# A change to a kernel

A Trainium2 kernel in raw Bass for eight cores. Each change is traced through the code before it is run; then its result is given, and at the end why.

## The inputs

From the reference program:

~~~python
D_MODEL = 1024
BATCH = 8
SEQ = 2048
DEPTH = 2
DEC_BATCH = 128
DEC_SEQ = 1
GM_HEADS = 4
GM_HEAD_DIM = D_MODEL // 8
GM_WIDTH = GM_HEADS * GM_HEAD_DIM
GM_CHUNK = 128
ML_HEADS = 4
ML_HEAD_DIM = D_MODEL // 8
ML_WIDTH = ML_HEADS * ML_HEAD_DIM
ML_CONV = 4
ML_CHUNK = 64
D_MIX = GM_WIDTH + ML_WIDTH
N_IN = 2 * GM_WIDTH + 2 * ML_WIDTH + 2 * ML_HEADS
MEM_TOKENS = 256
XA_HEADS = 4
XA_HEAD_DIM = D_MODEL // XA_HEADS
D_FF = 4 * D_MODEL
EPS = 1e-6
NEG = -1e30
def setup_inputs(seed: int = 0) -> dict:
    key = jax.random.key(seed)
    ks = iter(jax.random.split(key, 48))
    f32 = jnp.float32
    nrm = lambda shape, s: s * jax.random.normal(next(ks), shape, f32)
    gain = lambda shape: 1.0 + nrm(shape, 0.02)
    H, Dh = ML_HEADS, ML_HEAD_DIM
    return {
        "x_prompt": nrm((BATCH, SEQ, D_MODEL), 1.0),
        "x_sample": nrm((DEC_BATCH, DEC_SEQ, D_MODEL), 1.0),
        "mem_prompt": nrm((BATCH, MEM_TOKENS, D_MODEL), 1.0),
        "cache_mem_k": nrm((DEPTH, DEC_BATCH, MEM_TOKENS, XA_HEADS, XA_HEAD_DIM), 1.0),
        "cache_mem_v": nrm((DEPTH, DEC_BATCH, MEM_TOKENS, XA_HEADS, XA_HEAD_DIM), 1.0),
        "state_C": nrm((DEPTH, DEC_BATCH, H, Dh, Dh), 0.1),
        "state_n": nrm((DEPTH, DEC_BATCH, H, Dh), 0.1),
        "state_m": 2.0 + nrm((DEPTH, DEC_BATCH, H), 0.5),
        "state_conv": nrm((DEPTH, DEC_BATCH, ML_CONV - 1, ML_WIDTH), 1.0),
        "norm_mix_g": gain((DEPTH, D_MODEL)),
        "w_in": nrm((DEPTH, D_MODEL, N_IN), D_MODEL ** -0.5),
        "gm_v_norm_g": gain((DEPTH, GM_WIDTH)),
        "gm_ws": nrm((DEPTH, GM_HEADS, GM_CHUNK, GM_CHUNK), GM_CHUNK ** -0.5),
        "gm_bs": 1.0 + nrm((DEPTH, GM_HEADS, GM_CHUNK), 0.1),
        "ml_conv_w": nrm((DEPTH, ML_CONV, ML_WIDTH), 0.5),
        "ml_conv_b": nrm((DEPTH, ML_WIDTH), 0.01),
        "ml_wq": nrm((DEPTH, H, Dh, Dh), Dh ** -0.5),
        "ml_wk": nrm((DEPTH, H, Dh, Dh), Dh ** -0.5),
        "ml_wv": nrm((DEPTH, H, Dh, Dh), Dh ** -0.5),
        "ml_b_i": nrm((DEPTH, H), 0.1),
        "ml_b_f": jnp.linspace(3.0, 6.0, H, dtype=f32)[None, :] + nrm((DEPTH, H), 0.1),
        "ml_out_norm_g": gain((DEPTH, ML_WIDTH)),
        "ml_skip": 1.0 + nrm((DEPTH, ML_WIDTH), 0.1),
        "w_out": nrm((DEPTH, D_MIX, D_MODEL), D_MIX ** -0.5),
        "norm_mem_g": gain((DEPTH, D_MODEL)),
        "w_ck": nrm((DEPTH, D_MODEL, D_MODEL), D_MODEL ** -0.5),
        "w_cv": nrm((DEPTH, D_MODEL, D_MODEL), D_MODEL ** -0.5),
        "norm_xa_g": gain((DEPTH, D_MODEL)),
        "w_cq": nrm((DEPTH, D_MODEL, D_MODEL), D_MODEL ** -0.5),
        "w_co": nrm((DEPTH, D_MODEL, D_MODEL), D_MODEL ** -0.5),
        "norm_ffn_g": gain((DEPTH, D_MODEL)),
        "w_up": nrm((DEPTH, D_MODEL, D_FF), D_MODEL ** -0.5),
        "w_down": nrm((DEPTH, D_FF, D_MODEL), D_FF ** -0.5),
        "norm_f_g": gain((D_MODEL,)),
    }
~~~

## The kernel

This version passes the check below. Parts that the changes do not touch are left out, as marked.

~~~python
import math
from contextlib import ExitStack
import numpy as np
import concourse.bass as bass
import concourse.mybir as mybir
from concourse.bass_utils import run_bass_kernel_spmd
F32 = mybir.dt.float32
BF16 = mybir.dt.bfloat16
AF = mybir.ActivationFunctionType
ALU = mybir.AluOpType
AX = mybir.AxisListType
NCORES = 8
DEPTH = 2
D = 1024
NP = 2048
NS = 16
NT = NP // 128
MEM = 256
NIN = 2056
DFF = 4096
EPS = 1e-6
KS = 128.0 ** -0.5
SC = 1.0 / 16.0
GT = 2
GW = GT * 128
NG = NT // GT
R = NS
IN_SPECS = [
# ... lines 29 to 36 left out
    ("ml_out_norm_g", [DEPTH, 512]), ("ml_skip", [DEPTH, 512]), ("w_out", [DEPTH, D, D]),
    ("norm_mem_g", [DEPTH, D]), ("w_ck", [DEPTH, D, D]), ("w_cv", [DEPTH, D, D]),
    ("norm_xa_g", [DEPTH, D]), ("w_cq", [DEPTH, D, D]), ("w_co", [DEPTH, D, D]),
    ("norm_ffn_g", [DEPTH, D]), ("w_up", [DEPTH, D, DFF]), ("w_down", [DEPTH, DFF, D]),
    ("norm_f_g", [D]),
]
OUT_SPECS = [
    ("y_p", [NP, D]), ("y_s", [NS, D]), ("mk_o", [DEPTH, MEM, D]), ("mv_o", [DEPTH, MEM, D]),
    ("C_p", [DEPTH, 4, 128, 128]), ("n_p", [DEPTH, 4, 128]), ("m_p", [DEPTH, 4]), ("cv_p", [DEPTH, 3, 512]),
    ("C_s", [DEPTH, NS, 4, 128, 128]), ("n_s", [DEPTH, NS, 512]), ("m_s", [DEPTH, NS, 4]),
    ("cv_s", [DEPTH, NS, 3, 512]), ("gv_s", [DEPTH, NS, 512]),
]
RG, RX, RU, RV, RO, RM, RQ, RK, RKT, RE, RVV, RTOT = 0, 1, 3, 5, 7, 9, 11, 13, 15, 17, 18, 20
def merge(a, na, b, nb):
    ia = ib = 0
    while ia < na or ib < nb:
        if ib >= nb or (ia < na and ia * nb <= ib * na):
            next(a)
            ia += 1
        else:
            next(b)
            ib += 1
def lead(order, a, na, b, nb):
    for c in order:
        next(a if c == "a" else b)
    merge(a, na - order.count("a"), b, nb - order.count("b"))
def weave(a, na, b, nb):
    ia = ib = 0
    while ia < na or ib < nb:
        if ib >= nb or (ia < na and ia * nb <= ib * na):
            next(a)
            ia += 1
        else:
            next(b)
            ib += 1
        yield
class Steps:
    def __init__(self, sem, names):
        self.sem = sem
        self.names = {n: i + 1 for i, n in enumerate(names)}
        self.per = len(names)
        self.done = 0
    def at(self, l, name):
        return l * self.per + self.names[name]
    def inc(self, ins, l, name):
        self.done += 1
        assert self.done == self.at(l, name), name
        ins.then_inc(self.sem, 1)
def v4(ap, n=128):
    return ap.rearrange("p (h x) -> p h x", h=4)
def bc4(ap, r, n=128):
    return ap.unsqueeze(2).to_broadcast([r, 4, n])
def build_nc():
    nc = bass.Bass("TRN2", target_bir_lowering=False)
    I = {n: nc.dram_tensor(n, s, F32, kind="ExternalInput").ap() for n, s in IN_SPECS}
    O = {n: nc.dram_tensor(n, s, F32, kind="ExternalOutput").ap() for n, s in OUT_SPECS}
    with ExitStack() as top:
        def sem(name):
            return top.enter_context(nc.semaphore(name))
# ... lines 96 to 98 left out
        def sb(name, shape, dt, where=place):
            nbytes = int(np.prod(shape[1:])) * mybir.dt.size(dt)
            t = nc.alloc_sbuf_tensor_at(name, shape, dt, offset=where[0])
            where[0] += (nbytes + 31) // 32 * 32
            assert where[0] <= end, (name, where[0])
            return t
# ... lines 105 to 110 left out
        onesb = sb("onesb", [1, 128], BF16)
# ... lines 112 to 129 left out
        WsT = sb("WsT", [128, 4, 128], BF16, pl)
        bsr = sb("bsr", [1, 4, 128], BF16, pl)
# ... lines 132 to 136 left out
        hT = sb("hT", [128, 3, 8, GW], BF16, pl)
        uT_at = pl[0]
        uT = sb("uT", [128, 4, GW], BF16, pl)
        vtok = sb("vtok", [128, GT, 512], BF16, pl)
# ... lines 141 to 163 left out
        ST = sb("ST", [128, 4, 128], BF16, pl)
# ... lines 165 to 176 left out
        Gm = sb("G", [4, 4, GW], F32, pl)
# ... lines 178 to 260 left out
        KV = sb("KV", [128, 3, 2, D], F32, pl)
# ... lines 262 to 272 left out
        hqd = nc.dram_tensor("hqd", [DEPTH, R, D], F32, kind="Internal").ap()
# ... lines 274 to 283 left out
        PS = top.enter_context(nc.psum_tensor("PS", [128, 8, 512], F32))
        PT = PS[:, 7, :].bitcast(BF16).rearrange("p (a b x) -> p a b x", a=2, b=4)
        PF = [PS[:, 7 - i, :].bitcast(BF16)[:, 0:512].rearrange("p (b x) -> p b x", b=4) for i in range(2)]
        PSB = PS[:, 3:5, :].rearrange("p a (b x) -> p a b x", b=2)
        PSC = PS[:, 5:7, :].rearrange("p a (b x) -> p a b x", b=2)
        PH = PS[:, 3, :].bitcast(BF16).rearrange("p (a h x) -> p a h x", a=2, h=4)[:, 0]
# ... lines 290 to 302 left out
        s_wsm = sem("wqkv_loaded")
# ... lines 304 to 306 left out
        s_prepv = sem("mixer_prep_dve")
        s_prepp = sem("mixer_prep_pool")
        s_rfull = sem("ring_filled")
        s_rf = [sem("ring_emptied%d" % i) for i in range(2)]
# ... lines 311 to 313 left out
        s_vtok = sem("v_normed")
# ... lines 315 to 349 left out
        SPE = Steps(sem("sample_pe"), ["par", "tr", "qkv", "qT", "dec"]
                    + sum([["qC%d" % i] + ["kv%d" % (i // 2)] * (i % 2 == 0) for i in range(8)], []) + ["ym0", "ym1", "op0", "op1"])
        SACT = Steps(sem("sample_act"), ["uv", "th", "e0", "ln", "e1", "e3", "cxT", "qv", "k",
                                         "ym0", "ym1"])
        SPOOL = Steps(sem("sample_pool"), ["hz", "vr0", "vrs", "hr0", "hrs"])
        SDVE = Steps(sem("sample_dve"), ["mask", "hsum", "num0", "par", "pr0", "pr1", "cv", "cb", "gif", "fab", "ca0", "cab", "xmb", "cask",
# ... lines 356 to 383 left out
        APE = Steps(sem("sattn_pe"), ["hq0", "hq1", "sct", "pt"] + ["av%d" % s for s in range(R)] + ["atT", "co0", "co1"])
        AACT = Steps(sem("sattn_act"), ["hq0", "hq1", "exp", "att", "atT"])
        APOOL = Steps(sem("sattn_pool"), ["attz"])
        ADVE = Steps(sem("sattn_dve"), ["sc%d_%d" % (s, m) for s in range(R) for m in range(2)]
# ... lines 388 to 395 left out
        N_MIX, N_MIXS, N_MEM, N_ATTS, N_ATT, N_FFN, N_PER = 0, 16, 17, 19, 20, 36, 53
        def barrier(e, k):
            e.drain().then_inc(s_bar, 1)
            e.wait_ge(s_bar, 5 * k)
        def nslot(n, rows):
            t = n % N_PER - N_ATT
            return nsta[0:rows, t, :] if 0 <= t < 33 and n < DEPTH * N_PER else nst[0:rows, n % 8, :]
        SQ = list(range(4))
# ... lines 404 to 409 left out
        def sq_at(n):
            t = n % N_PER - N_ATT
            if n >= DEPTH * N_PER or not -1 <= t < 33:
                return n
            return n + 4 if t < 0 else n - 1 if t < 4 else n - t + SQ.index(t)
# ... lines 415 to 429 left out
        def pool_rstd(e, n, rows):
            ns = nslot(n, rows)
            e.wait_ge(s_ss, sq_at(n) + 1)
            e.tensor_scalar(out=ns[:, 1:2], in0=ns[:, 0:1], scalar1=1.0 / D, scalar2=EPS,
                            op0=ALU.mult, op1=ALU.add).then_inc(s_r0, 1)
            e.wait_ge(s_r0, sq_at(n) + 1)
            e.tensor_tensor(out=ns[:, 1:2], in0=ns[:, 1:2], in1=mhalf[0:rows, 0:1],
                            op=ALU.pow).then_inc(s_rs, 1)
        def dve_scale(e, n, xin, rows):
            e.wait_ge(s_rs, sq_at(n) + 1)
            e.scalar_tensor_tensor(out=hn[0:rows, n % 2, :], in0=xin, scalar=nslot(n, rows)[:, 1:2], in1=gbc[0:rows, :],
                                   op0=ALU.mult, op1=ALU.mult).then_inc(s_hn, 1)
        def pe_transpose(e, n, rows, halves=(0, 1)):
            e.wait_ge(s_hn, n + 1)
            for hf in halves:
                if 2 * n + hf > 0:
                    e.wait_ge(s_hT, 2 * n + hf)
                for kk in range(4):
                    k = hf * 4 + kk
                    ins = e.transpose(PT[:, hf, kk, 0:rows], hn[0:rows, n % 2, k * 128:(k + 1) * 128],
                                      identb[0:rows, 0:rows])
                ins.then_inc(s_hnT, 1)
        def act_copy_out(e, n, dst, rows, halves=(0, 1)):
            for hf in halves:
                e.wait_ge(s_hnT, 2 * n + hf + 1)
                e.activation(out=dst[:, hf * 4:(hf + 1) * 4, :], in_=PT[:, hf, :, 0:rows],
                             func=AF.Copy).then_inc(s_hT, 1)
        def ring(G, r):
            last = G % NG == NG - 1
            i = RTOT * G + 2 * (G // NG) + r + (2 if last and r >= RM else 0)
            return i % 2, i // 2, i + 1
        def ring_z(l, q):
            i = RTOT * (NG * l + NG - 1) + 2 * l + RM + q
            return i % 2, i // 2, i + 1
        G0, G1, G2, G3 = [Gm[:, i, :] for i in range(4)]
        def pe_prep(e, l):
            e.wait_ge(s_mixc, 160 * (l + 1))
            e.transpose(PS[:, 2, 0:28], pstage[0:28, :], identf[0:28, 0:28]).then_inc(s_prep, 1)
            e.wait_ge(s_prepp, l + 1)
            for h in range(4):
                ins = e.transpose(PS[:, 3, 128 * h:128 * (h + 1)], wsm[:, h, :], identf[:])
            ins.then_inc(s_prep, 1)
        def pe_mixN(e, l, g, j, halves=(0, 1)):
            pe_transpose(e, l * N_PER + N_MIX + GT * g + j, 128, halves)
        def pe_mixA(e, l, g):
            G = l * NG + g
            p = g % 2
            hx = hT[:, g % 3]
            def fill(r):
                b, k, full = ring(G, r)
                if k > 0:
                    e.wait_ge(s_rf[b], k)
                return PS[:, b, :]
            ps = fill(RG)
            e.wait_ge(s_hT, 2 * (l * N_PER + N_MIX + GT * g + GT))
            for k in range(8):
                if g == 0 and k == 0:
                    e.wait_ge(s_win["g"], 16 * (l + 1))
                for q in range(2):
                    ins = e.matmul(ps[32 * q:32 * q + 4, 0:GW], lhsT=Win[:, k, 2048 + 4 * q:2052 + 4 * q], rhs=hx[:, k, :],
                                   start=k == 0, stop=k == 7)
            ins.then_inc(s_rfull, 1)
            yield
            for r, c0 in ((RX, 1024), (RU, 0)):
                for c in range(2):
                    ps = fill(r + c)
                    if g == 0 and c == 0:
                        e.wait_ge(s_win["x" if r == RX else "u"], 16 * (l + 1))
                    for hh in range(2):
                        o = c0 + (2 * c + hh) * 128
                        for k in range(8):
                            ins = e.matmul(ps[:, hh * GW:(hh + 1) * GW], lhsT=Win[:, k, o:o + 128], rhs=hx[:, k, :],
                                           start=k == 0, stop=k == 7)
                    ins.then_inc(s_rfull, 1)
                    yield
            for j in range(GT):
# ... lines 506 to 508 left out
                for k in range(8):
                    ins = e.matmul(ps, lhsT=hx[:, k, j * 128:(j + 1) * 128], rhs=Win[:, k, 512:1024],
                                   start=k == 0, stop=k == 7)
                ins.then_inc(s_rfull, 1)
                yield
            for c in range(2):
# ... lines 515 to 517 left out
                for hh in range(2):
                    o = 1536 + (2 * c + hh) * 128
                    for k in range(8):
                        ins = e.matmul(ps[:, hh * GW:(hh + 1) * GW], lhsT=Win[:, k, o:o + 128], rhs=hx[:, k, :],
                                       start=k == 0, stop=k == 7)
                ins.then_inc(s_rfull, 1)
                if g == NG - 1:
                    pe_transpose(e, l * N_PER + N_MIXS, R, (c,))
                yield
            for j in range(GT):
                if g == NG - 1 and j == 1:
                    pe_smp_in(e, l)
                yield
            for c in range(2):
                ps = fill(RM + c)
                if c == 0:
                    e.wait_ge(s_vtok, GT * (G + 1))
                    if g == 0:
                        e.wait_ge(s_wsm, 64 * (l + 1))
                        e.wait_ge(s_prepv, 2 * (l + 1))
                e.matmul(ps, lhsT=onesb[0:1, 0:128], rhs=bsr[0:1, 2 * c:2 * c + 2, :].unsqueeze(2).to_broadcast([1, 2, GT, 128]),
                         start=True, stop=False)
                for hh in range(2):
                    h = 2 * c + hh
                    for j in range(GT):
                        o = hh * GW + j * 128
                        ins = e.matmul(ps[:, o:o + 128], lhsT=vtok[:, j, h * 128:(h + 1) * 128], rhs=WsT[:, h, :],
                                       start=False, stop=hh == 1 and j == GT - 1)
                ins.then_inc(s_rfull, 1)
                yield
            for r, w in ((RQ, wq), (RK, wk)):
                for c in range(2):
                    ps = fill(r + c)
                    e.wait_ge(s_ca, 2 * G + c + 1)
                    for hh in range(2):
                        h = 2 * c + hh
                        ins = e.matmul(ps[:, hh * GW:(hh + 1) * GW], lhsT=w[:, h, :], rhs=caT[p][:, h, :], start=True, stop=True)
                    ins.then_inc(s_rfull, 1)
                    yield
            for j in range(GT):
                sl = slice(j * 128, (j + 1) * 128)
                ps = fill(RKT + j)
                for h in range(4):
                    ins = e.matmul(ps[:, h * 128:(h + 1) * 128], lhsT=caT[p][:, h, sl], rhs=wk[:, h, :], start=True, stop=True)
                ins.then_inc(s_rfull, 1)
                if g + 1 < NG and j == 1:
                    pe_mixN(e, l, g + 1, 0, (0,))
                yield
            ps = fill(RE)
            e.wait_ge(s_g, 9 * (G + 1))
            for q, Gq in enumerate((G1, G0)):
                for j in range(GT):
                    o = q * 8 + j * 4
                    e.transpose(ps[:, o:o + 4], Gq[0:4, j * 128:(j + 1) * 128], identf[0:4, 0:4])
            e.matmul(ps[:, 16:24], lhsT=onesf[0:4, :], rhs=Gd[:, :, :].rearrange("p h j -> p (h j)"), start=True, stop=True)
            for j in range(GT):
                ins = e.transpose(ps[:, 24 + j * 4:28 + j * 4], G3[0:4, j * 128:(j + 1) * 128], identf[0:4, 0:4])
            ins.then_inc(s_rfull, 1)
            if g + 1 < NG:
                pe_mixN(e, l, g + 1, 0, (1,))
            yield
            for j in range(GT):
# ... lines 580 to 582 left out
                for h in range(4):
                    ins = e.matmul(ps[:, h * 128:(h + 1) * 128], lhsT=xmb[:, h, sl], rhs=wv[:, h, :], start=True, stop=True)
                ins.then_inc(s_rfull, 1)
                if g + 1 < NG:
                    pe_mixN(e, l, g + 1, 1, (j,))
                yield
        def pe_mixB(e, l, g):
            G = l * NG + g
            p = g % 2
            def scores(j):
                sl = slice(j * 128, (j + 1) * 128)
                b, k, full = ring(G, RKT + j)
                e.wait_ge(s_rf[b], k + 1)
                for h in range(4):
                    ins = e.matmul(PS[:, 2, h * 128:(h + 1) * 128], lhsT=kT[p][:, h, sl], rhs=qT[p][:, h, sl],
                                   start=True, stop=True)
                ins.then_inc(s_S, 1)
            scores(0)
            for j in range(GT):
                T = GT * G + j
# ... lines 603 to 650 left out
        def pe_mix_end(e, l):
            for cc in range(4):
                ins = e.transpose(PS[0:3, 2, cc * 128:(cc + 1) * 128], xmT[:, cc, GW:GW + 3], identf[:])
            ins.then_inc(s_mend, 1)
            e.wait_ge(s_mendv, 3 * l + 1)
            e.matmul(PS[:, 3, 0:4], lhsT=onesf[0:4, :], rhs=Gd[:, :, 0], start=True, stop=True).then_inc(s_mend, 1)
            e.wait_ge(s_mendv, 3 * l + 3)
            e.transpose(PS[0:4, 4, 0:128], nflat[:].rearrange("p a b -> p (a b)"), identf[:]).then_inc(s_mend, 1)
        def act_mixN(e, l, g, j, halves=(0, 1)):
            n = l * N_PER + N_MIX + GT * g + j
            act_copy_out(e, n, hT[:, g % 3, :, j * 128:(j + 1) * 128], 128, halves)
        def act_mixsq(e, l, g, j):
            if l == 0:
                e.wait_ge(s_x[g], 16)
            act_sumsq(e, l * N_PER + N_MIX + GT * g + j, xP[:, GT * g + j, :], 128)
        def act_mixA(e, l, g):
            G = l * NG + g
            p = g % 2
            def full(r):
                b, k, n = ring(G, r)
                e.wait_ge(s_rfull, n)
                return PS[:, b, :]
            def freed(r):
                return s_rf[ring(G, r)[0]]
            def conv_tanh(c):
                e.wait_ge(s_cv, 12 * G + 6 * c + 6)
                e.activation(out=tht[:, 2 * c:2 * c + 2, :], in_=cacc[:, 2 * c:2 * c + 2, :], func=AF.Tanh).then_inc(s_th, 1)
            ps = full(RG)
            e.activation(out=Gm[:, 0, :], in_=ps[0:4, 0:GW], func=AF.Identity, bias=bif[:, 0:1])
            e.activation(out=Gm[:, 1, :], in_=ps[32:36, 0:GW], func=AF.Identity, bias=bif[:, 1:2]).then_inc(freed(RG), 1)
            yield
            for c in range(2):
# ... lines 683 to 686 left out
                for hh in range(2):
                    cc = 2 * c + hh
                    ins = e.activation(out=cacc[:, cc, :], in_=ps[:, hh * GW:(hh + 1) * GW], func=AF.Identity,
                                       scale=pcol[:, 12 + cc:13 + cc], bias=pcol[:, 16 + cc:17 + cc])
                ins.then_inc(freed(RX + c), 1)
                yield
            for c in range(2):
                ps = full(RU + c)
                e.activation(out=uT[:, 2 * c:2 * c + 2, :], in_=ps.rearrange("p (a x) -> p a x", a=2),
                             func=AF.Gelu_apprx_tanh).then_inc(freed(RU + c), 1)
                if g + 1 < NG:
                    act_mixsq(e, l, g + 1, c)
# ... lines 699 to 703 left out
            for j in range(GT):
                ps = full(RV + j)
                b, k, _ = ring(G, RV + j)
                e.activation(out=vg[:, j, :], in_=ps, func=AF.Gelu_apprx_tanh).then_inc(s_rf[b], 1)
                e.wait_ge(s_rf[b], k + 1)
                e.activation(out=vtok[:, j, :], in_=vg[:, j, :], func=AF.Square,
                             accum_out=vst[:, j, 0:1]).then_inc(s_vss, 1)
                yield
            for c in range(2):
                conv_tanh(c)
                ps = full(RO + c)
                e.activation(out=sigo[p][:, 2 * c:2 * c + 2, :], in_=ps.rearrange("p (a x) -> p a x", a=2), func=AF.Tanh,
                             scale=0.5).then_inc(freed(RO + c), 1)
                if g == NG - 1:
                    if c == 0:
                        e.wait_ge(SPOOL.sem, SPOOL.at(l, "hz"))
                    act_copy_out(e, l * N_PER + N_MIXS, hTs[:, :, 0:R], R, (c,))
                yield
            for j in range(GT):
                if g == NG - 1 and j == 1:
                    act_smp_in(e, l)
                yield
            for c in range(2):
                if c == 1:
                    e.wait_ge(s_g, 9 * G + 1)
                    e.activation(out=G2, in_=G2, func=AF.Exp, scale=-1.0).then_inc(s_ga, 1)
                    e.wait_ge(s_ga, 2 * G + 1)
                    e.activation(out=G2, in_=G2, func=AF.Ln, bias=1.0).then_inc(s_ga, 1)
                yield
            for r, dst, scl in ((RQ, qT, 1.0), (RK, kT, KS)):
                for c in range(2):
                    ps = full(r + c)
                    e.activation(out=dst[p][:, 2 * c:2 * c + 2, :], in_=ps.rearrange("p (a x) -> p a x", a=2), func=AF.Copy,
                                 scale=scl).then_inc(freed(r + c), 1)
                    yield
            for j in range(GT):
                ps = full(RKT + j)
                e.activation(out=Ktok[p][:, j, :], in_=ps, func=AF.Copy, scale=KS).then_inc(freed(RKT + j), 1)
                if g + 1 < NG and j == 1:
                    if g >= 2:
                        e.wait_ge(s_op, 4 * (G - 1))
                    act_mixN(e, l, g + 1, 0, (0,))
                yield
            ps = full(RE)
            e.activation(out=Em[:, p, 0:3, :], in_=ps[:, 0:24].rearrange("p (q x) -> p q x", q=3), func=AF.Exp)
            e.activation(out=Em[:, p, 3, :], in_=ps[:, 24:32], func=AF.Exp, scale=-1.0).then_inc(freed(RE), 1)
            if g + 1 < NG:
                act_mixN(e, l, g + 1, 0, (1,))
            yield
            for j in range(GT):
                if g + 1 < NG:
                    act_mixN(e, l, g + 1, 1, (j,))
                yield
        def act_mixB(e, l, g):
            G = l * NG + g
            for j in range(GT):
                T = GT * G + j
# ... lines 761 to 774 left out
        def act_mix_end(e, l):
            e.wait_ge(s_mend, 3 * l + 1)
            e.activation(out=mend[0:3, :], in_=PS[0:3, 2, :], func=AF.Copy).then_inc(s_mends, 1)
            e.wait_ge(s_mend, 3 * l + 2)
            e.activation(out=emf[:].rearrange("p a b -> p (a b)"), in_=PS[:, 3, 0:4], func=AF.Exp,
                         scale=-1.0).then_inc(s_mends, 1)
            e.wait_ge(s_mend, 3 * l + 3)
            e.activation(out=nend[0:4, :], in_=PS[0:4, 4, 0:128], func=AF.Copy).then_inc(s_mends, 1)
        def dve_prep(e, l):
            e.wait_ge(s_gbc, 16 * (4 * l + 1))
            e.wait_ge(s_prep, 2 * l + 1)
            e.tensor_scalar(out=pcol[:, 24:28], in0=PS[:, 2, 24:28], scalar1=0.5 * 128.0 ** 0.5, scalar2=None, op0=ALU.mult)
            e.tensor_scalar(out=pcol[:, 0:24], in0=PS[:, 2, 0:24], scalar1=0.5, scalar2=None, op0=ALU.mult).then_inc(s_prepv, 1)
            e.wait_ge(s_prep, 2 * l + 2)
            e.tensor_copy(out=WsT[:], in_=PS[:, 3, :].rearrange("p (h t) -> p h t", h=4)).then_inc(s_prepv, 1)
            e.wait_ge(s_prepv, 2 * (l + 1))
        def dve_mixN(e, l, g, j):
            dve_scale(e, l * N_PER + N_MIX + GT * g + j, xP[:, GT * g + j, :], 128)
        def dve_mixA(e, l, g):
            G = l * NG + g
            p = g % 2
            def full(r):
                b, k, n = ring(G, r)
                e.wait_ge(s_rfull, n)
                return PS[:, b, :]
            def emptied(r):
                b, k, _ = ring(G, r)
                e.wait_ge(s_rf[b], k + 1)
            def conv(c):
                for jj in range(3):
                    for cc in (2 * c, 2 * c + 1):
                        acc = cacc[:, cc, :]
                        if jj > 0:
                            e.wait_ge(s_cv, 12 * G + 6 * c + 2 * jj - 1 + cc % 2)
                        e.scalar_tensor_tensor(out=acc, in0=xmT[:, cc, jj:jj + GW], scalar=pcol[:, jj * 4 + cc:jj * 4 + cc + 1],
                                               in1=acc, op0=ALU.mult, op1=ALU.add).then_inc(s_cv, 1)
            def act(c):
                e.wait_ge(s_th, 2 * G + c + 1)
                e.scalar_tensor_tensor(out=caT[p][:, 2 * c:2 * c + 2, :], in0=tht[:, 2 * c:2 * c + 2, :], scalar=1.0,
                                       in1=cacc[:, 2 * c:2 * c + 2, :], op0=ALU.add, op1=ALU.mult).then_inc(s_ca, 1)
            def vnorm(j):
                e.wait_ge(s_vrs, GT * G + j + 1)
                e.scalar_tensor_tensor(out=vtok[:, j, :], in0=vg[:, j, :], scalar=vst[:, j, 1:2], in1=gvbc[:],
                                       op0=ALU.mult, op1=ALU.mult).then_inc(s_vtok, 1)
            yield
            yield
# ... lines 821 to 827 left out
            conv(1)
            yield
            for j in range(GT):
                if g == NG - 1 and j == 0:
                    dve_scale(e, l * N_PER + N_MIXS, xS[:, :], R)
                yield
            for j in range(GT):
                vnorm(j)
                yield
            for c in range(2):
                act(c)
                yield
            for c in range(2):
                ps = full(RM + c)
                e.tensor_tensor(out=hT[:, g % 3, 2 * c:2 * c + 2, :], in0=ps.rearrange("p (a x) -> p a x", a=2),
                                in1=uT[:, 2 * c:2 * c + 2, :], op=ALU.mult).then_inc(s_rf[ring(G, RM + c)[0]], 1)
                yield
            e.wait_ge(s_ga, 2 * G + 2)
            e.scalar_tensor_tensor(out=G1, in0=G1, scalar=0.0, in1=G2, op0=ALU.min, op1=ALU.subtract).then_inc(s_g, 1)
            e.wait_ge(s_g, 9 * G + 2)
            for j in range(GT):
                sl = slice(j * 128, (j + 1) * 128)
                e.tensor_tensor_scan(out=G2[:, sl], data0=G1[:, sl], data1=onesf[0:4, :], initial=0.0,
                                     op0=ALU.add, op1=ALU.min).then_inc(s_g, 1)
            yield
            e.tensor_tensor_scan(out=G3, data0=G1, data1=G0, initial=mc[:, 0:1] if g > 0 else 0.0,
                                 op0=ALU.add, op1=ALU.max).then_inc(s_g, 1)
            yield
            e.wait_ge(s_g, 9 * G + 5)
            e.tensor_copy(out=mc[:, 0:1], in_=G3[:, GW - 1:GW]).then_inc(s_g, 1)
            e.tensor_tensor(out=G1, in0=G2, in1=G3, op=ALU.subtract).then_inc(s_g, 1)
            yield
            e.tensor_tensor(out=G0, in0=G0, in1=G2, op=ALU.subtract).then_inc(s_g, 1)
            e.tensor_tensor(out=Gd[:], in0=G2[:, 127:GW:128].unsqueeze(1).to_broadcast([4, 4, GT]),
                            in1=identf[0:4, 0:4].unsqueeze(2).to_broadcast([4, 4, GT]), op=ALU.mult).then_inc(s_g, 1)
            yield
            for j in range(GT):
                if g + 1 < NG:
                    dve_mixN(e, l, g + 1, j)
                yield
            yield
            for j in range(GT):
                if j == 0:
                    emptied(RE)
                w = Em[:, p, 1, 4 * j:4 * j + 4].rearrange("p (a b) -> p a b", a=2)
                e.tensor_copy(out=cV[:, p, j, :, :, 128], in_=w)
                ps = full(RVV + j)
                e.tensor_tensor(out=cV[:, p, j, :, :, 0:128], in0=ps.rearrange("p (a b x) -> p a b x", a=2, b=2),
                                in1=w.unsqueeze(3).to_broadcast([128, 2, 2, 128]),
                                op=ALU.mult).then_inc(s_rf[ring(G, RVV + j)[0]], 1)
                yield
        def dve_mixB(e, l, g):
            G = l * NG + g
            p = g % 2
            for j in range(GT):
                T = GT * G + j
                sl = slice(j * 128, (j + 1) * 128)
                def sm(i):
                    return small[:, j, i, :, :]
# ... lines 887 to 890 left out
                e.tensor_tensor(out=ST[:], in0=PS[:, 2, :].rearrange("p (h t) -> p h t", h=4),
                                in1=maskst[:, :].unsqueeze(1).to_broadcast([128, 4, 128]), op=ALU.mult).then_inc(s_ST, 1)
                yield
                e.wait_ge(s_num, T + 1)
# ... lines 895 to 911 left out
                e.tensor_tensor(out=hct[:, j, :].rearrange("p (a b x) -> p a b x", a=2, b=2), in0=PSB[:, :, :, 0:128],
                                in1=sm(3).unsqueeze(3).to_broadcast([128, 2, 2, 128]), op=ALU.mult).then_inc(s_hct, 1)
                yield
                e.wait_ge(s_hcT, T + 1)
# ... lines 916 to 933 left out
        def dve_mix_end(e, l):
            e.wait_ge(s_cst, NT * (l + 1))
            e.tensor_tensor(out=Gd[:, :, 0], in0=G3[:, GW - 1:GW].to_broadcast([4, 4]), in1=identf[0:4, 0:4],
                            op=ALU.mult).then_inc(s_mendv, 1)
            e.wait_ge(s_mends, 3 * l + 2)
            e.tensor_tensor(out=Ctmp[:], in0=Cst[:], in1=emf[:].unsqueeze(3).to_broadcast([128, 2, 2, 129]),
                            op=ALU.mult).then_inc(s_mendv, 1)
            e.wait_ge(s_mendv, 3 * l + 2)
            e.tensor_copy(out=nflat[:], in_=Ctmp[:, :, :, 128]).then_inc(s_mendv, 1)
        def pool_const(e):
# ... lines 944 to 947 left out
            e.memset(onesf[:], 1.0).then_inc(s_const, 1)
            e.memset(onesb[:], 1.0).then_inc(s_const, 1)
            e.wait_ge(s_const, 3)
            e.affine_select(out=maskst[:], in_=onesf[:], pattern=[[1, 128]], compare_op=ALU.is_ge, fill=0.0, base=0,
# ... lines 952 to 960 left out
        def pool_mix_loads(e, l):
            def win(c, c0, c1):
                e.dma_start(out=Win[:, :, c0:c1], in_=I["w_in"][l][:, c0:c1].rearrange("(k p) n -> p k n", p=128)).then_inc(
                    s_win[c], 16)
# ... lines 965 to 968 left out
            win("o", 1536, 2048)
            e.dma_start(out=wq[:], in_=I["ml_wq"][l].rearrange("h d e -> d h e")).then_inc(s_wsm, 16)
            e.dma_start(out=wk[:], in_=I["ml_wk"][l].rearrange("h d e -> d h e")).then_inc(s_wsm, 16)
            e.dma_start(out=wv[:], in_=I["ml_wv"][l].rearrange("h d e -> d h e")).then_inc(s_wsm, 16)
            e.dma_start(out=bsr[:], in_=I["gm_bs"][l].rearrange("(o h) t -> o h t", o=1)).then_inc(s_wsm, 16)
            e.dma_start(out=Wout[:], in_=I["w_out"][l].rearrange("(k p) n -> p k n", p=128)).then_inc(s_wout, 16)
            e.wait_ge(s_mixc, 160 * (l + 1))
            e.affine_select(out=wsm[:], in_=wsm[:], pattern=[[0, 4], [-1, 128]], compare_op=ALU.is_ge, fill=0.0, base=0,
                            channel_multiplier=1).then_inc(s_prepp, 1)
        def pool_prep(e, l):
            if l == 0:
                pool_mix_loads(e, l)
            e.memset(Cst[:], 0.0).then_inc(s_cset, 1)
            e.memset(Cbf[:], 0.0).then_inc(s_cset, 1)
        def pool_mixA(e, l, g):
            G = l * NG + g
# ... lines 985 to 995 left out
            b, k, _ = ring(G, RX + 1)
            e.wait_ge(s_rf[b], k + 1)
            e.tensor_copy(out=xmb[:, :, :], in_=xmT[:, :, 3:GW + 3]).then_inc(s_xmb, 1)
            yield
# ... lines 1000 to 1025 left out
        def pool_mixB(e, l, g):
            G = l * NG + g
            for j in range(GT):
                T = GT * G + j
# ... lines 1030 to 1045 left out
            def row(out, in_, **kw):
                e.dma_start(out=out, in_=in_, **kw).then_inc(s_mixc, 16)
# ... lines 1048 to 1057 left out
        def sp_mix_end(e, l):
            e.wait_ge(s_mends, 3 * l + 1)
            e.dma_start(out=O["cv_p"][l], in_=mend[0:3, :]).then_inc(s_mst, 16)
            e.dma_start(out=O["m_p"][l].rearrange("(p o) -> p o", o=1), in_=G3[0:4, GW - 1:GW]).then_inc(s_mst, 16)
            e.wait_ge(s_mendv, 3 * l + 2)
            e.dma_start(out=O["C_p"][l].rearrange("(a b) k v -> k a b v", a=2), in_=Ctmp[:, :, :, 0:128]).then_inc(s_mst, 16)
            e.wait_ge(s_mends, 3 * l + 3)
            e.dma_start(out=O["n_p"][l], in_=nend[0:4, :]).then_inc(s_mst, 16)
        NSMP = 15
        KVB = (2, 3, 5, 6)
        def hs(t, h, n=32):
            return t[32 * h:32 * h + n]
        def pe_smp_in(e, l):
            e.wait_ge(s_hT, 2 * (l * N_PER + N_MIXS) + 2)
            for q in range(2):
                b, n, full = ring_z(l, q)
                e.wait_ge(s_rf[b], n)
                for i, c0 in enumerate(((0, 512), (1024, 1536))[q]):
                    for k in range(8):
                        for h in range(4):
                            ins = e.matmul(PS[32 * h:32 * h + 32, b, i * 128:(i + 1) * 128], lhsT=hTs[:, k, :],
                                           rhs=Win[:, k, c0 + h * 128:c0 + (h + 1) * 128], start=k == 0, stop=k == 7)
                if q == 0:
                    for k in range(8):
                        for h in range(4):
                            ins = e.matmul(PS[32 * h:32 * h + 32, b, 256:258], lhsT=hTs[:, k, :],
                                           rhs=Win[:, k, 2048 + h:2056:4], start=k == 0, stop=k == 7)
                ins.then_inc(s_rfull, 1)
        def act_smp_in(e, l):
            b, n, full = ring_z(l, 0)
            e.wait_ge(s_rfull, full)
            SACT.inc(e.activation(out=uvs[:], in_=PS[:, b, 0:256].rearrange("p (a x) -> p a x", a=2),
                                  func=AF.Gelu_apprx_tanh), l, "uv")
            e.activation(out=zg[:], in_=PS[:, b, 256:258], func=AF.Copy).then_inc(s_rf[b], 1)
            b, n, full = ring_z(l, 1)
            e.wait_ge(s_rfull, full)
            e.activation(out=xms[:], in_=PS[:, b, 0:128], func=AF.Copy)
            e.activation(out=os_[:], in_=PS[:, b, 128:256], func=AF.Tanh, scale=0.5).then_inc(s_rf[b], 1)
            e.wait_ge(SACT.sem, SACT.at(l, "uv"))
            e.activation(out=zj[:], in_=uvs[:, 1, :], func=AF.Square, accum_out=gs[:, 0:1])
        def pool_ckv(e, l):
            e.wait_ge(s_rfull, ring_z(l, 1)[2])
            for w, name, s_w in ((Wck, "w_ck", s_wck), (Wcv, "w_cv", s_wcv)):
                e.dma_start(out=w[:], in_=I[name][l].rearrange("(k p) n -> p k n", p=128)).then_inc(s_w, 16)
# ... lines 1102 to 1189 left out
            def after(name):
                e.wait_ge(SDVE.sem, SDVE.at(l, name))
            def act(name):
                e.wait_ge(SACT.sem, SACT.at(l, name))
            def pe(name):
                e.wait_ge(SPE.sem, SPE.at(l, name))
            def tt(name, out, in0, in1, op):
                SDVE.inc(e.tensor_tensor(out=out, in0=in0, in1=in1, op=op), l, name)
            def ts(name, out, in0, s, op):
                SDVE.inc(e.tensor_scalar(out=out, in0=in0, scalar1=s, scalar2=None, op0=op), l, name)
            def stt(name, out, in0, s, in1, op0, op1, **kw):
                SDVE.inc(e.scalar_tensor_tensor(out=out, in0=in0, scalar=s, in1=in1, op0=op0, op1=op1, **kw), l, name)
            def g(i):
                return gs[:, i:i + 1]
            def wvmask(j):
                tt("wvm%d" % j, wvm[:], wv_s[:].unsqueeze(1).to_broadcast([128, 4, 128]),
                   mask32[:, 4 * j:4 * j + 4].unsqueeze(2).to_broadcast([128, 4, 128]), ALU.mult)
# ... lines 1207 to 1338 left out
        def pool_smp_rows(e, l):
            G = l * NG + NG - 1
            e.wait_ge(s_rfull, ring(G, RVV + 1)[2])
            e.wait_ge(s_op, 4 * G)
            e.memset(cs[:], 0.0).then_inc(s_szero, 1)
            e.memset(n0[:], 0.0).then_inc(s_szero, 1)
            e.memset(m0[:], 0.0).then_inc(s_szero, 1)
        def c_load(e, l, i):
            e.dma_start(out=C0t[i % 4], in_=I["sC"][l, 2 * i:2 * i + 2].rearrange("s h k v -> k s h v")).then_inc(s_c0[i % 4], 16)
        def sp_smp_rows(e, l):
            def row(out, in_, **kw):
                e.dma_start(out=out, in_=in_, **kw).then_inc(s_sld, 16)
            G = l * NG + NG - 1
            e.wait_ge(s_hn, l * N_PER + N_MIXS + 1)
            e.dma_start(out=gbc[:], in_=I["norm_mem_g"][l].partition_broadcast(128)).then_inc(s_gbc, 16)
            b, k, _ = ring(G, RM + 1)
            e.wait_ge(s_rf[b], k + 1)
            e.dma_start(out=memt[:], in_=I["mem"].rearrange("(t p) d -> p t d", p=128)).then_inc(s_mem, 16)
            e.wait_ge(s_ca, 2 * (G + 1))
# ... lines 1358 to 1371 left out
            def out(o, i, **kw):
                e.dma_start(out=o, in_=i, **kw).then_inc(s_sst, 16)
# ... lines 1374 to 1398 left out
        def pe_memn(e, l):
            for mt in range(2):
                pe_transpose(e, l * N_PER + N_MEM + mt, 128)
                yield
        def act_memn(e, l):
            n = l * N_PER + N_MEM
            e.wait_ge(s_mem, 16 * (l + 1))
            for mt in range(2):
                act_sumsq(e, n + mt, memt[:, mt, :], 128)
            e.wait_ge(s_op, 4 * (l * NG + NG - 1))
            for mt in range(2):
                act_copy_out(e, n + mt, mnT[:, :, mt * 128:(mt + 1) * 128], 128)
                yield
        def dve_memn(e, l):
            e.wait_ge(s_gbc, 16 * (4 * l + 2))
            for mt in range(2):
                dve_scale(e, l * N_PER + N_MEM + mt, memt[:, mt, :], 128)
                yield
        def pool_memn(e, l):
            for mt in range(2):
                pool_rstd(e, l * N_PER + N_MEM + mt, 128)
                yield
        NMK = 36
        def pe_memkv(e, l):
            i = NMK * l
            def fill():
                b, k = i % 2, i // 2
                if k > 0:
                    e.wait_ge(s_mev[b], k)
                return PS[:, b, :]
# ... lines 1429 to 1502 left out
        def dve_memkv(e, l):
            for q in range(NMK):
                i = NMK * l + q
                oi = 8 * l + q
                if q == 0:
                    e.wait_ge(s_mst, 64 * (l + 1))
                if q < 8:
                    mt, hf = (q % 4) // 2, q % 2
                    e.wait_ge(s_mev[i % 2], i // 2 + 1)
                    e.tensor_copy(out=(mkb if q < 4 else mvb)[:, mt, hf * 512:(hf + 1) * 512], in_=kvo[oi % 3][:]).then_inc(s_mkvb, 1)
                yield
        SB = (0, 1, 2)
        NATT, NATS = 98, 87
        def pe_att(e, l):
            n = l * N_PER + N_ATT
            def score(t, hp):
                u = 2 * (16 * l + t) + hp
                if hp == 0:
                    e.wait_ge(s_hT, 2 * (n + t + 1))
                if u >= 3:
                    e.wait_ge(s_ex, 2 * (u - 2))
                for k in range(8):
                    ins = e.matmul(PS[:, SB[u % 3], :], lhsT=hxT[:, t % 2, k, :], rhs=Aw[:, k, hp * 512:(hp + 1) * 512],
                                   start=k == 0, stop=k == 7)
                ins.then_inc(s_sc, 1)
            def turn(t):
                T = 16 * l + t
                e.wait_ge(s_pn, 2 * T + 2)
                if T > 0:
                    e.wait_ge(s_pTe, T)
                dst = PS[:, 3, :].bitcast(BF16)
                for h in range(4):
                    for mt in range(2):
                        o = (2 * h + mt) * 128
                        ins = e.transpose(dst[:, o:o + 128], Pn[:, t % 2, h, mt * 128:(mt + 1) * 128], identb[:])
                ins.then_inc(s_pTf, 1)
            def out(t, hf):
                T = 16 * l + t
# ... lines 1541 to 1643 left out
        def act_att(e, l):
            n = l * N_PER + N_ATT
            def square(t):
                act_sumsq(e, n + t, xP[:, t, :], 128)
            def spread(t, halves=(0, 1)):
                if t >= 2:
                    e.wait_ge(s_sc, 2 * (16 * l + t - 1))
                act_copy_out(e, n + t, hxT[:, t % 2], 128, halves)
            def exp(t, hp):
                u = 2 * (16 * l + t) + hp
                e.wait_ge(s_nm, u + 1)
                for hh in range(2):
                    e.activation(out=Pun[:, hp, hh, :], in_=PS[:, SB[u % 3], hh * MEM:(hh + 1) * MEM], func=AF.Exp,
                                 bias=sms[:, u % 4, 0, hh:hh + 1], accum_out=sms[:, u % 4, 1, hh:hh + 1]).then_inc(s_ex, 1)
            spread(0)
            yield
            for t in range(18):
# ... lines 1661 to 1669 left out
                if t <= 16:
                    if t > 0:
                        T = 16 * l + t - 1
# ... lines 1673 to 1695 left out
        def act_att_end(e, l):
            e.wait_ge(ADVE.sem, ADVE.at(l, "co1"))
            act_sumsq(e, l * N_PER + N_FFN + 16, xS[:, :], R)
# ... lines 1699 to 1725 left out
        def dve_att(e, l):
            n = l * N_PER + N_ATT
            def scale(t):
                e.wait_ge(s_hnT, 2 * (n + t - 1))
                dve_scale(e, n + t, xP[:, t, :], 128)
            def peak(t, hp):
                u = 2 * (16 * l + t) + hp
                e.wait_ge(s_sc, u + 1)
                e.tensor_reduce(out=sms[:, u % 4, 0, :], in_=PS[:, SB[u % 3], :].rearrange("p (a m) -> p a m", a=2),
                                axis=AX.X, op=ALU.max, negate=True).then_inc(s_nm, 1)
            def share(t, hp):
                u = 2 * (16 * l + t) + hp
                e.wait_ge(s_ex, 2 * u + 2)
                e.reciprocal(out=sms[:, u % 4, 2, :], in_=sms[:, u % 4, 1, :]).then_inc(s_rc, 1)
                e.wait_ge(s_rc, u + 1)
                if hp == 0 and t >= 2:
                    e.wait_ge(s_pTf, 16 * l + t - 1)
                for hh in range(2):
                    ins = e.tensor_scalar(out=Pn[:, t % 2, 2 * hp + hh, :], in0=Pun[:, hp, hh, :],
                                          scalar1=sms[:, u % 4, 2, hh:hh + 1], scalar2=None, op0=ALU.mult)
                ins.then_inc(s_pn, 1)
            def add(t, hf):
                e.wait_ge(s_of, 2 * (16 * l + t) + hf + 1)
                xv = xP[:, t, hf * 512:(hf + 1) * 512]
                e.tensor_tensor(out=xv, in0=PS[:, 5 + hf, :], in1=xv, op=ALU.add).then_inc(s_oa, 1)
# ... lines 1751 to 1777 left out
            def after(name):
                e.wait_ge(ADVE.sem, ADVE.at(l, name))
# ... lines 1780 to 1818 left out
        def pool_att(e, l):
            APOOL.inc(e.memset(att_s[:], 0.0), l, "attz")
            for t in SQ[4:-1]:
                pool_rstd(e, l * N_PER + N_ATT + t, 128 if t < 32 else R)
                if t == 15:
                    e.wait_ge(APE.sem, APE.at(l, "hq1"))
                    for c in range(2):
                        load_up(e, l, c)
        def kv_load(e, l, t):
            q = 2 * R * l + t
            e.dma_start(out=KV[:, q % 3], in_=I["ck" if t < R else "cv"][l, t % R].rearrange("(t p) d -> p t d", p=128)).then_inc(
                s_kv[q % 3], 16)
# ... lines 1831 to 1847 left out
        FB = ((0, 416), (416, 832), (832, 1248), (1248, 1664), (1664, NP + R))
        FUP, FDN = 20, 34
        def ffn_rows(j):
            return 128 if j < NT else R
        def ffn_x(j):
            return xP[:, j, :] if j < NT else xS[:, :]
        def up_index(l, c):
            return 4 * (2 * FUP + FDN) * l + (2 * FUP + FDN) * (c // 2) + FUP * (c % 2)
        def slot_value(l, c):
            return 16 * (l * (3, 3, 2)[c % 3] + c // 3 + 1)
# ... lines 1858 to 1870 left out
        def act_ffn_copy(e, l, j):
            n = l * N_PER + N_FFN + j
            rows = ffn_rows(j)
            for hf in range(2):
                e.wait_ge(s_hnT, 2 * n + hf + 1)
                e.activation(out=hfT[:, hf * 4:(hf + 1) * 4, j * 128:j * 128 + rows], in_=PF[hf][:, :, 0:rows],
                             func=AF.Copy).then_inc(s_hT, 1)
        def pe_ffn(e, l):
            n = l * N_PER + N_FFN
            def fill(i):
                if i >= 6:
                    e.wait_ge(s_ff[i % 6], i // 6)
                return PS[:, i % 6, :]
# ... lines 1884 to 1937 left out
        def add_index(l, fq, j):
            return up_index(l, 2 * fq) + 2 * FUP + 2 * j + 1
        def act_final(e, t):
            n = DEPTH * N_PER + t
            rows = ffn_rows(t)
            i = add_index(DEPTH - 1, 3, t)
            e.wait_ge(s_ff[i % 6], i // 6 + 1)
            if t >= 2:
                e.wait_ge(s_yo, t - 1)
            e.activation(out=hn[0:rows, n % 2, :], in_=ffn_x(t), func=AF.Square,
                         accum_out=nst[0:rows, n % 8, 0:1]).then_inc(s_ss, 1)
        def dve_ffn_scale(e, l, j):
            n = l * N_PER + N_FFN
            e.wait_ge(s_hnT, 2 * (n + j - 1))
            dve_scale(e, n + j, ffn_x(j), ffn_rows(j))
# ... lines 1953 to 1970 left out
        def dve_final(e, t):
            n = DEPTH * N_PER + t
            rows = ffn_rows(t)
            if t == 0:
                e.wait_ge(s_gbc, 16 * (4 * DEPTH + 1))
            e.wait_ge(s_rs, n + 1)
            if t >= 2:
                e.wait_ge(s_yst[t % 2], 16 * (t // 2))
            e.scalar_tensor_tensor(out=yo[0:rows, t % 2, :], in0=ffn_x(t), scalar=nst[0:rows, n % 8, 1:2], in1=gbc[0:rows, :],
                                   op0=ALU.mult, op1=ALU.mult).then_inc(s_yo, 1)
        def load_up(e, l, c):
            e.dma_start(out=Wup[:, c % 3], in_=I["w_up"][l][:, c * 512:(c + 1) * 512].rearrange(
                "(k p) n -> p k n", p=128)).then_inc(s_wup[c % 3], 16)
        def pool_ffn(e, l):
            n = l * N_PER + N_FFN
            def load_dn(c):
                e.dma_start(out=Wdn[c % 3][:], in_=I["w_down"][l][c * 512:(c + 1) * 512, :].rearrange(
                    "(k p) n -> p k n", p=128)).then_inc(s_wdn[c % 3], 16)
# ... lines 1989 to 2181 left out
            def _(e):
                pe_program(e)
            @block.scalar
            def _(e):
                act_program(e)
            @block.vector
            def _(e):
                dve_program(e)
            @block.gpsimd
            def _(e):
                pool_program(e)
            @block.sync
            def _(e):
                sp_program(e)
    return nc
_NC_CACHE = {}
# ... lines 2198 to 2241 left out
~~~

## The check

Each version is built for the chip and then run in the instruction-level simulator with its race detector on. The run must end, and the outputs must be finite and agree with the reference within bounds. A version can fail by a data race, a semaphore race, a deadlock, NaN or inf, wrong values, a read of memory that it has not written, or a refusal by the build. The simulator fills memory that was never written with NaN and refuses most reads of bytes that still belong to an earlier tile.

## Change 1, to the kernel above

~~~diff
--- before.py
+++ after.py
@@ -46,7 +46,7 @@
     ("C_s", [DEPTH, NS, 4, 128, 128]), ("n_s", [DEPTH, NS, 512]), ("m_s", [DEPTH, NS, 4]),
     ("cv_s", [DEPTH, NS, 3, 512]), ("gv_s", [DEPTH, NS, 512]),
 ]
-RG, RX, RU, RV, RO, RM, RQ, RK, RKT, RE, RVV, RTOT = 0, 1, 3, 5, 7, 9, 11, 13, 15, 17, 18, 20
+RG, RX, RU, RV, RO, RQ, RK, RKT, RM, RE, RVV, RTOT = 0, 1, 3, 5, 7, 9, 11, 13, 15, 17, 18, 20
 def merge(a, na, b, nb):
     ia = ib = 0
     while ia < na or ib < nb:
@@ -456,10 +456,10 @@
                              func=AF.Copy).then_inc(s_hT, 1)
         def ring(G, r):
             last = G % NG == NG - 1
-            i = RTOT * G + 2 * (G // NG) + r + (2 if last and r >= RM else 0)
+            i = RTOT * G + 2 * (G // NG) + r + (2 if last and r >= RQ else 0)
             return i % 2, i // 2, i + 1
         def ring_z(l, q):
-            i = RTOT * (NG * l + NG - 1) + 2 * l + RM + q
+            i = RTOT * (NG * l + NG - 1) + 2 * l + RQ + q
             return i % 2, i // 2, i + 1
         G0, G1, G2, G3 = [Gm[:, i, :] for i in range(4)]
         def pe_prep(e, l):
@@ -528,23 +528,6 @@
                 if g == NG - 1 and j == 1:
                     pe_smp_in(e, l)
                 yield
-            for c in range(2):
-                ps = fill(RM + c)
-                if c == 0:
-                    e.wait_ge(s_vtok, GT * (G + 1))
-                    if g == 0:
-                        e.wait_ge(s_wsm, 64 * (l + 1))
-                        e.wait_ge(s_prepv, 2 * (l + 1))
-                e.matmul(ps, lhsT=onesb[0:1, 0:128], rhs=bsr[0:1, 2 * c:2 * c + 2, :].unsqueeze(2).to_broadcast([1, 2, GT, 128]),
-                         start=True, stop=False)
-                for hh in range(2):
-                    h = 2 * c + hh
-                    for j in range(GT):
-                        o = hh * GW + j * 128
-                        ins = e.matmul(ps[:, o:o + 128], lhsT=vtok[:, j, h * 128:(h + 1) * 128], rhs=WsT[:, h, :],
-                                       start=False, stop=hh == 1 and j == GT - 1)
-                ins.then_inc(s_rfull, 1)
-                yield
             for r, w in ((RQ, wq), (RK, wk)):
                 for c in range(2):
                     ps = fill(r + c)
@@ -562,6 +545,23 @@
                 ins.then_inc(s_rfull, 1)
                 if g + 1 < NG and j == 1:
                     pe_mixN(e, l, g + 1, 0, (0,))
+                yield
+            for c in range(2):
+                ps = fill(RM + c)
+                if c == 0:
+                    e.wait_ge(s_vtok, GT * (G + 1))
+                    if g == 0:
+                        e.wait_ge(s_wsm, 64 * (l + 1))
+                        e.wait_ge(s_prepv, 2 * (l + 1))
+                e.matmul(ps, lhsT=onesb[0:1, 0:128], rhs=bsr[0:1, 2 * c:2 * c + 2, :].unsqueeze(2).to_broadcast([1, 2, GT, 128]),
+                         start=True, stop=False)
+                for hh in range(2):
+                    h = 2 * c + hh
+                    for j in range(GT):
+                        o = hh * GW + j * 128
+                        ins = e.matmul(ps[:, o:o + 128], lhsT=vtok[:, j, h * 128:(h + 1) * 128], rhs=WsT[:, h, :],
+                                       start=False, stop=hh == 1 and j == GT - 1)
+                ins.then_inc(s_rfull, 1)
                 yield
             ps = fill(RE)
             e.wait_ge(s_g, 9 * (G + 1))
@@ -720,11 +720,9 @@
                     act_copy_out(e, l * N_PER + N_MIXS, hTs[:, :, 0:R], R, (c,))
                 yield
             for j in range(GT):
-                if g == NG - 1 and j == 1:
-                    act_smp_in(e, l)
-                yield
-            for c in range(2):
-                if c == 1:
+                if j == 1:
+                    if g == NG - 1:
+                        act_smp_in(e, l)
                     e.wait_ge(s_g, 9 * G + 1)
                     e.activation(out=G2, in_=G2, func=AF.Exp, scale=-1.0).then_inc(s_ga, 1)
                     e.wait_ge(s_ga, 2 * G + 1)
@@ -743,6 +741,8 @@
                     if g >= 2:
                         e.wait_ge(s_op, 4 * (G - 1))
                     act_mixN(e, l, g + 1, 0, (0,))
+                yield
+            for c in range(2):
                 yield
             ps = full(RE)
             e.activation(out=Em[:, p, 0:3, :], in_=ps[:, 0:24].rearrange("p (q x) -> p q x", q=3), func=AF.Exp)
@@ -837,11 +837,6 @@
             for c in range(2):
                 act(c)
                 yield
-            for c in range(2):
-                ps = full(RM + c)
-                e.tensor_tensor(out=hT[:, g % 3, 2 * c:2 * c + 2, :], in0=ps.rearrange("p (a x) -> p a x", a=2),
-                                in1=uT[:, 2 * c:2 * c + 2, :], op=ALU.mult).then_inc(s_rf[ring(G, RM + c)[0]], 1)
-                yield
             e.wait_ge(s_ga, 2 * G + 2)
             e.scalar_tensor_tensor(out=G1, in0=G1, scalar=0.0, in1=G2, op0=ALU.min, op1=ALU.subtract).then_inc(s_g, 1)
             e.wait_ge(s_g, 9 * G + 2)
@@ -864,6 +859,11 @@
             for j in range(GT):
                 if g + 1 < NG:
                     dve_mixN(e, l, g + 1, j)
+                yield
+            for c in range(2):
+                ps = full(RM + c)
+                e.tensor_tensor(out=hT[:, g % 3, 2 * c:2 * c + 2, :], in0=ps.rearrange("p (a x) -> p a x", a=2),
+                                in1=uT[:, 2 * c:2 * c + 2, :], op=ALU.mult).then_inc(s_rf[ring(G, RM + c)[0]], 1)
                 yield
             yield
             for j in range(GT):
~~~

### Trace

1. Hunks in order.
 - Constants: the ring order becomes RQ 9, RK 11, RKT 13, RM 15, with RE 17 and RVV 18 unchanged.
 - `ring` and `ring_z`: the two sample fills of the last group now sit before RQ instead of before RM. This touches banks 0 and 1, `s_rf` and `s_rfull`.
 - `pe_mixA`: the RM block (`bsr`, `vtok`, `WsT`) leaves its place before RQ, together with the waits on `s_vtok`, `s_wsm` and `s_prepv`, and returns after RKT.
 - `act_mixA`: the softplus pair on `G2` (`s_g`, `s_ga`) moves one slot earlier. The two empty slots move after RKT.
 - `dve_mixA`: the gating product (`hT`, `uT`, RM bank) moves after `dve_mixN`.

2. Ring arithmetic. For G=0, RO+1 is index 8, RQ 9 and 10, RK 11 and 12, RKT 13 and 14, RM 15 and 16, RE 17. For the last group of layer 0, G=7: `ring_z(0,0)` = 140+9 = 149, `ring_z(0,1)` = 150, RQ = 140+9+2 = 151, RM = 157, RVV+1 = 161. For G=8, RG = 160+2 = 162. No gap or repeat. The PE fills in that order: the RO slots, `pe_smp_in` at j==1, RQ, RK, RKT, RM, RE. Closed.

3. Do different engines' `s_rf` increments get out of order? Bank 1 for G=0 runs 13 (ACT), 15 (DVE), 17 (ACT), 19 (DVE). `fill` waits `e.wait_ge(s_rf[b], k)` before each refill, so each eviction precedes the next fill on its bank and hence the next increment. Closed.

4. Can the moved DVE product deadlock? DVE now does the gate scans, then `dve_mixN`, then waits for RM. PE reaches RM after RKT and `pe_mixN(e, l, g + 1, 0, (0,))`, which waits `s_hn`, incremented by `dve_mixN` before DVE waits for RM. ACT copies that half at its own RKT step. RE waits `s_g` 9(G+1), all incremented before DVE's RM wait. RE (17) also needs RM's bank 1 freed, and DVE does that after `vtok` work already issued. No cycle appears.

5. The ACT move: `e.wait_ge(s_g, 9 * G + 1)` comes one slot earlier. The writer of that first count is in omitted lines. The printed DVE increments are the second through ninth, and the second waits on `s_ga`, as before. No ACT work that could feed it lies between the old and new places except the yields. Nothing visible fails.

6. Is `hT` or `uT` disturbed by the later product? The product writes `hT[:, g % 3, 0:4]`, while `act_mixN` for g+1 writes `(g+1) % 3`. PE reads of `hx` come in earlier fills, and RM's `s_rfull` follows them, since matmuls complete in program order. `memt` loading waits for `ring(G, RM + 1)` emptied, which follows the renumbering and still means that the last `uT` read is done. Closed.

7. Who orders the weights read by RQ and RK? `wq`, `wk`, `wv` and `bsr` are filled by four Pool DMAs, each `.then_inc(s_wsm, 16)`. The PE waited `e.wait_ge(s_wsm, 64 * (l + 1))` at g == 0 in the RM block, ahead of RQ. In the new order the g=0 sequence is `ps = fill(RQ)`, `e.wait_ge(s_ca, 2 * G + c + 1)`, then `e.matmul(..., lhsT=w[:, h, :], ...)` with `w` = `wq`. The `s_wsm` wait now follows RQ, RK and RKT, six fills too late.

8. Does another wait carry the ordering? `s_ca` comes from DVE `act(c)`, which depends on `s_th`, `s_cv` and `pcol`. None of those printed depends on `s_wsm`. `s_prepp` in `pe_prep` comes from Pool's `affine_select` on `wsm`; it is issued after the `wq` DMA but waits only for `s_mixc`, so it says nothing of that DMA's landing. `s_win` covers the `Win` columns, whose DMAs precede `wq` on the same queue. The Trainium skill's DMA page states that two DMAs through one engine are not ordered and that only the full completion count means the data landed. The omitted lines 506 to 508 and 515 to 517 stand in the RV and RO blocks; `pe_program` is not shown. No printed line closes this.

9. Consequence. For l=0, g=0 the PE reads `wq` and `wk` with no order against the DMA writes to them. Whether values also go wrong depends on timing, but the absent order does not.

10. `wv` at RVV, and `bsr` and `WsT` at RM, remain behind the moved waits. `s_prepv` for `WsT` moves with its only reader here.

11. The ring, the gates and the gating product hold. The fault is the `wq`/`wk` read ahead of `s_wsm`, unordered on every schedule. A data race is the forecast, ahead of a read of unwritten weights, which needs a late DMA.

Verdict before the run: it fails with a data race (chance of passing: 7 in 100).

### Result

The version failed with a data race.

~~~text
RaceCondition: Single-core race (core 0)
READ(wq_57) without proper synchronization with prior op WRITE(wq_57) that updates wqkv_loaded to 16, but this READ only waited on wqkv_loaded >= 0. The prior op is SDMA packets on SWDGE queue 0 (qPoolDynamic) engines 0,1,2,3,4,5,6,7,8,9,10,11,12,13,14,15 (#5 on engine 0).
Prior Instruction I-22198 :  PL DMACopy out=[dt.bfloat16@wq_57_set:[[512, 128], [128, 4], [1, 128]]] in=[dt.float32@ml_wq_set:[[128, 128], [16384, 4], [1, 128]]] queue=qPoolDynamic mode=Copy oob_is_err=True cce_op=AluOpType.bypass single_packet=False ant_dge_precooked=False  update:S[wqkv_loaded]+=16
Current Instruction I-355 :  PE Matmult out=[dt.float32@PS_set+512:[[4096, 128], [1, 256]]] in=[dt.bfloat16@caT0_73_set:[[1024, 128], [1, 256]], dt.bfloat16@wq_57_set:[[512, 128], [1, 128]]] start_tensor_calc=True stop_tensor_calc=True tile_size=(128, 128) tile_position=(0, 0) 
~~~

## Trying a fix

Step 7 found this. The message's write of `wq` raises `wqkv_loaded` (`s_wsm`) to 16; its PE read into `PS` at offset 512, bank 1, is the first RQ matmul, having waited for 0. A repair must wait for all 64 before RQ, covering `wk` too.

~~~diff
--- before.py
+++ after.py
@@ -532,4 +532,6 @@
                 for c in range(2):
                     ps = fill(r + c)
+                    if g == 0 and r == RQ and c == 0:
+                        e.wait_ge(s_wsm, 64 * (l + 1))
                     e.wait_ge(s_ca, 2 * G + c + 1)
                     for hh in range(2):
~~~

The PE now waits for all four small weight loads before its first read of `wq`, and `wk`, `wv` and `bsr` are read later on the same engine. `s_prepv` still precedes the reader of `WsT`. The wait adds no increment and sits where the old order had it, ahead of RQ, so a new deadlock is unlikely. What remains is a fault that the early stop hid, perhaps in left-out waits or in the moved DVE product. Chance of passing: 85 in 100.

The patched version passed the check.

The pass confirms the cause: the first RQ matmul now comes behind the full `s_wsm` count. It cures the fault and keeps the whole reordering. RQ also waits for `wv` and `bsr`, as before the change, since the four loads share one count. The old wait in the RM block remains, now redundant. The pass covers the simulator alone, as the patched version was not run on a chip.

## Why change 1 failed

The Trainium skill's DMA page gives the rule: a DMA's data counts as landed only once its semaphore's full count has arrived. In the passing kernel the PE met `e.wait_ge(s_wsm, 64 * (l + 1))` in the RM block, ahead of RQ in its stream, so that wait protected `wq` and `wk` as well.

A chip is exposed too, since nothing holds the matmul until the weights land; whether it would read stale bytes was not run.

The trace in hindsight. The forecast of a data race was right, by the right cause. Steps 7 and 8 decided it.

Steps 1 and 5 are false in one number: "moves one slot earlier" and "comes one slot earlier". The `G2` pair went from `c == 1` of the loop just before the RQ copies to `j == 1` of the loop before that one, two yields earlier. The finding does not depend on it.

Step 5 rested on the unprinted writer of the first `s_g` count, and step 6's `memt` claim on unprinted placement. Step 8 left lines 506 to 508, 515 to 517 and `pe_program` open; the message settles that none of them made the PE wait on `s_wsm` before the first RQ matmul. The pass of the patched version settles the doubts in steps 4 to 6 for the simulator.

To carry over. When a block is moved later in an in-order engine stream, list each wait it carries and check every reader that now runs ahead of it, including readers of other buffers counted on the same semaphore, as `wq` and `wk` are here.
